# Two transformer blocks: gated mixers, routed experts, stick-breaking and gated linear attention

A Trainium2 kernel in Tile, and a series of changes to it. Each change is traced through the code, then its result is given.

The residual `X` stays in SBUF for 512 tokens in four 128-token tiles, while weights stream by DMA through rotating slots and are split into high and low parts where the products need precision. The first block mixes a gated MLP with a chunked recurrence (`hgrn`), and then routes each token to two of 32 experts, which `experts` handles in 16 pairs: gather, two up products, activation, down product, and a scatter-add by `back`. The second block runs stick-breaking attention (`sticks`), gated linear attention (`gla`) and a ReLU-squared MLP. TensorE writes PSUM banks that are handed out by tag ("acc", "h", "tr", "m" and others), and ScalarE and VectorE evacuate them. The framework derives the semaphores and slot waits from tile accesses, and `issue_after` adds ordering edges on top.

## The inputs

The reference program's inputs, by name, type and shape:

~~~text
x: float32 [1, 512, 1024]
p: float32 [1, 1, 512, 256]
g_mix: float32 [1, 1024]
w_in: float32 [1, 1024, 5120]
gm_ln_g: float32 [1, 512]
gm_ln_b: float32 [1, 512]
gm_w_sp: float32 [1, 8, 128, 128]
gm_b_sp: float32 [1, 8, 128]
w_up_a: float32 [1, 512, 1024]
hg_lb_param: float32 [2, 512]
hg_norm_g: float32 [1, 512]
w_up_b: float32 [1, 512, 1024]
w_out: float32 [1, 1024, 1024]
g_ffn: float32 [1, 1024]
w_grp: float32 [1, 1024, 4]
w_exp: float32 [1, 1024, 32]
w1: float32 [1, 32, 1024, 512]
w3: float32 [1, 32, 1024, 512]
w2: float32 [1, 32, 512, 1024]
g_ple: float32 [1, 1024]
w_pg: float32 [1, 1024, 1024]
w_ple: float32 [1, 256, 1024]
g_final: float32 [1024]
norm_mix_2: float32 [1, 1024]
w_in_2: float32 [1, 1024, 6672]
w_gate_up_2: float32 [1, 16, 512]
b_gate_up_2: float32 [1, 512]
gla_norm_2: float32 [1, 256]
w_proj_sb_2: float32 [1, 512, 1024]
w_proj_gla_2: float32 [1, 1024, 1024]
w_out_2: float32 [1, 1024, 1024]
norm_mlp_2: float32 [1, 1024]
w_ff1_2: float32 [1, 1024, 4096]
w_ff2_2: float32 [1, 4096, 1024]
norm_final_2: float32 [1024]
~~~

## The kernel

This version passes the check below. Parts that the changes do not touch are left out, as marked.

~~~python
from contextlib import ExitStack, contextmanager
from itertools import chain, cycle
import concourse.bass as bass
import concourse.tile as tile
from concourse import mybir
F32 = mybir.dt.float32
F32R = mybir.dt.float32r
BF = mybir.dt.bfloat16
I32 = mybir.dt.int32
U8 = mybir.dt.uint8
U32 = mybir.dt.uint32
AF = mybir.ActivationFunctionType
OP = mybir.AluOpType
AX = mybir.AxisListType
PSUM = bass.MemoryType.PSUM
P = 128
T = 512
NT = T // P
D = 1024
KD = D // P
EPS = 1e-6
RD = 32.0
RING = 8
TMP = 5
LA = 0
LB = 1
PLE_AT = 9
AHEAD = 9
HI0 = 2048
NEG = -3.0e38
def f32v(ap):
    return ap.bitcast(F32)
def f32r(ap):
    return ap.bitcast(F32R)
class Net:
    def __init__(self, ctx, tc):
        self.ctx, self.tc, self.nc = ctx, tc, tc.nc
        self.cst = ctx.enter_context(tc.tile_pool(name="cst", bufs=1))
        self.ps, self.kind = None, {}
        self.tanh = None
        self.parts = 1
        self.ring = ctx.enter_context(tc.tile_pool(name="ring", bufs=RING))
        self.wk = ctx.enter_context(tc.tile_pool(name="wk", bufs=2))
    def pool(self, name, bufs=1, side="left"):
        return self.tc.tile_pool(name=name, bufs=bufs, side=side, reuse_waits="tile")
    @contextmanager
    def banks(self, **kind):
        self.kind = kind or {"acc": 4, "tr": 2, "m": 2}
        self.trm = cycle(("tr", "m"))
        self.accs = cycle(("acc", "h") if "h" in kind else ("acc",))
        with self.tc.tile_pool(name="ps", bufs=1, space=PSUM, reuse_waits="tile") as self.ps:
            yield
    def bank(self, kind, name, n=1):
        return self.ps.tile([P, 512] if n == 1 else [P, n, 512], F32, tag=kind, bufs=self.kind[kind], name=name)
    def acc(self, name="acc"):
        return self.bank(next(self.accs), name)
    def trp(self, name="trp"):
        return self.bank("tr", name)
    def either(self, name):
        return self.bank(next(self.trm), name)
    def misc(self, name="misc"):
        return self.bank("m", name)
    def tmp(self, name, shape=(P, 512), dt=F32, tag="t", bufs=TMP):
        return self.wk.tile(list(shape), dt, tag=tag, bufs=bufs, name=name)
    def constants(self, a):
        nc, cst = self.nc, self.cst
        X = cst.tile([P, NT, D], F32, name="X")
        self.X = X
        pool = self.ctx.enter_context(self.pool("hs"))
        self.hs = [(pool, "h%d" % i, 1) for i in range(4)]
        self.new_hT()
        n = KD + 4 * KD + 12
        graw = cst.tile([n, P], F32, name="graw")
        nc.sync.dma_start(graw[:KD], a["g_mix"][0].rearrange("(k p) -> k p", p=P))
        self.w0 = [self.ring.tile([P, 4, 512], F32, tag="w", name="wraw") for _ in range(2)]
# ... lines 76 to 79 left out
        self.ss = cst.tile([P, NT, 4], F32, name="ss")
# ... lines 81 to 92 left out
        io = cst.tile([P, P], F32, name="io")
# ... lines 94 to 96 left out
        ident = cst.tile([P, P], F32, name="ident")
        nc.vector.tensor_scalar(ident, io, 0.0, None, op0=OP.is_equal)
        self.ident = ident
        self.graw, self.gc, self.col = graw, cst.tile([P, n], F32, name="gc"), col
        self.r1 = cst.tile([P, NT], F32, name="r1")
        self.mhalf = cst.tile([P, 16], F32, name="mhalf")
        nc.vector.memset(self.mhalf, -0.5)
    def new_hT(self):
        tiles = [slot_tile(s, F32R) for s in self.hs]
        self.hT = [Blocks(tiles, i) for i in range(2)]
# ... lines 107 to 115 left out
    def g(self, name, k):
        c = self.col[name] + k
        return self.gc[:, c:c + 1]
    def bcast_row(self, pool, name, src, n):
        t = pool.tile([P, n], F32, name=name)
        self.nc.sync.dma_start(t, bass.AP(tensor=src.tensor, offset=src.offset, ap=[[0, P], [1, n]]))
        return t
    def rpow(self, out, ms):
        n = ms.shape[1]
        self.nc.gpsimd.tensor_tensor(out, ms, self.mhalf[:, :n], op=OP.pow)
    def split(self, hi, lo, src, scale=1.0, dve=False, pool=None):
        nc = self.nc
        if dve:
# ... lines 129 to 133 left out
        else:
            nc.vector.scalar_tensor_tensor(lo, src, scale, f32v(hi), op0=OP.mult, op1=OP.subtract)
    def split3(self, parts, src, dve=False):
        nc, r = self.nc, self.tmp("r3", src.shape) if src.shape[1] == 512 else self.tmp("r3s", src.shape, tag="r3s", bufs=2)
        if dve:
# ... lines 139 to 147 left out
    def hilo(self, pool, name, k, n=T):
        return (pool.tile([P, k, n], F32R, name=name + "_h"), pool.tile([P, k, n], F32R, name=name + "_l"))
    def sumsq(self, t, n, x=None, col=0, eng=0):
# ... lines 151 to 153 left out
        jk = self.wk.tile([P, 512], BF, tag="jk", bufs=1, name="jk")
# ... lines 155 to 158 left out
    def rnorm(self, t):
        st = self.wk.tile([P, 2], F32, tag="st", bufs=8, name="st")
# ... lines 161 to 163 left out
        return st[:, 1:2]
    def step(self, gname, scale=None, dst=None, n=2):
        nc = self.nc
        hT = dst or self.hT
        xs = {}
        def go(t):
            r = (scale or self.rnorm)(t)
            for j in range(2):
                x = self.X[:, t, j * 512:(j + 1) * 512]
                if r is not None:
                    xn = self.tmp("xn")
                    if j:
                        go.ins[j] = nc.scalar.activation(xn, x, AF.Copy, scale=r).ins
                    else:
                        go.ins[j] = nc.vector.tensor_scalar(xn, x, r, None, op0=OP.mult).ins
                    x = xn
                xs[t, j] = x
            if t % n == n - 1:
                for j in range(2):
                    self.turn(gname, hT, [xs[u, j] for u in range(t - n + 1, t + 1)], t - n + 1, j)
        go.ins = [None, None]
        return go
    def turn(self, gname, hT, xs, t, j):
        n = len(xs)
        s = slice(t * P, (t + n) * P)
        m = 4 // n
        for k in range(0, 4, m):
            p = self.trp()
            for i in range(m):
                for u in range(n):
                    self.nc.tensor.transpose(p[:, (i * n + u) * P:(i * n + u + 1) * P],
                                             xs[u][:, (k + i) * P:(k + i + 1) * P], self.ident)
            for i in range(m):
                kk = 4 * j + k + i
                self.split(hT[0][:, kk, s], hT[1][:, kk, s], p[:, i * n * P:(i + 1) * n * P], self.g(gname, kk))
    def wraw(self, src, k, n):
        raw = self.ring.tile([P, k, n], F32, tag="w", name="wraw")
        self.nc.sync.dma_start(raw, src.rearrange("(k p) n -> p k n", p=P))
        return raw
    def wtile(self, src, k, n):
        return self.wsplit(self.wraw(src, k, n), k, n)
    def wsplit(self, raw, k, n, dst=None, pool=()):
        h, l = dst or [self.ring.tile([P, k, n], F32R, tag="w", name=x) for x in ("whi", "wlo")]
# ... lines 207 to 210 left out
    def mm3(self, out, lh, ll, rh, rl, start, stop, **kw):
# ... lines 212 to 214 left out
        mm(out, lhsT=ll, rhs=rh, start=False, stop=stop, **kw)
    def fm_acc(self, out, w, m, x, nk, start=True, stop=True, k0=0):
        s = slice(m * P, (m + 1) * P)
        for k in range(nk):
            self.mm3(out, w[0][:, k, s], w[1][:, k, s], x[0][:, k0 + k, :], x[1][:, k0 + k, :],
                     start and k == 0, stop and k == nk - 1)
    def tm_acc(self, out, x, t, ws, start=True, stop=True, k0=0):
        s = slice(t * P, (t + 1) * P)
        kk = [(w, k) for w in ws for k in range(w[0].shape[1])]
# ... lines 224 to 231 left out
    def th1(self, src, name="th"):
        e = self.tmp(name)
        self.tanh = self.nc.scalar.activation(e, src, AF.Tanh, scale=0.5).ins
        return e
    def proj_fm(self, wsrc, cols, hT, evac, halves=0, lead=None):
# ... lines 237 to 253 left out
        for i in range(halves, n):
            w = self.wtile(wsrc[:, c0 + i * 256:c0 + (i + 1) * 256], KD, 256)
            for m in range(2):
                p = self.acc()
                self.fm_acc(p, w, m, hT, KD)
                evac(2 * i + m, p)
    def proj_tm(self, wsrc, c0, hT, evac, loaded=None, ws=None, done=None, pool=None, lead={}):
        if ws is None:
            raws = (self.wraw(wsrc[q * 512:(q + 1) * 512, c0:c0 + 512], 4, 512) for q in range(2))
            ws = [self.wsplit(r, 4, 512, pool and [next(pool), next(pool)]) for r in (list(raws) if loaded else raws)]
        if loaded:
            loaded()
        for t in range(NT):
            p = self.acc()
            for q in range(2):
                self.tm_acc(p, hT, t, ws[q:q + 1], start=q == 0, stop=q == 1, k0=4 * q)
                if done and t and not q:
                    done(t - 1)
            evac(t, p)
            if t in lead:
                lead[t]()
def mixer1(N, a, mg):
    nc = N.nc
    w_in = a["w_in"][0]
    with ExitStack() as ctx:
# ... lines 279 to 289 left out
        for c in range(4):
# ... lines 291 to 298 left out
            raw = N.ring.tile([P, 8, 256], F32, tag="w", name="wraw")
# ... lines 300 to 318 left out
        def add(t, p):
            xs = N.X[:, t, n * 512:(n + 1) * 512]
            nc.vector.tensor_tensor(xs, p, xs, op=OP.add)
            N.sumsq(t, n)
# ... lines 323 to 326 left out
def gmlp(N, a, w_in, hT, ya):
    nc = N.nc
    with N.pool("gm") as gm:
        lng = N.bcast_row(gm, "lng", a["gm_ln_g"][0], 512)
        lnb = N.bcast_row(gm, "lnb", a["gm_ln_b"][0], 512)
        bsp = gm.tile([P, 4, P], F32, name="bsp")
# ... lines 333 to 336 left out
        wsp = gm.tile([P, 8, P], F32, name="wsp")
        nc.sync.dma_start(wsp, a["gm_w_sp"][0].rearrange("g t s -> t g s"))
        wspT = gm.tile([P, 8, P], F32, name="wspT")
# ... lines 340 to 346 left out
        v = gm.tile([P, NT, 512], F32, name="v")
        u = gm.tile([P, 4, 512], F32, name="u")
        def ev(t, p):
            nc.scalar.activation(v[:, t, :], p, AF.Gelu_apprx_tanh)
            st = N.wk.tile([P, 12], F32, tag="bn", bufs=4, name="bn")
# ... lines 352 to 359 left out
        def eu(m, p):
            nc.scalar.activation(u[:, m, :], p, AF.Gelu_apprx_tanh)
# ... lines 362 to 374 left out
def hgrn(N, a, w_in, hT, yb):
    nc = N.nc
    C = 64
    with N.pool("hg") as hg:
        rst = hg.tile([P, T], F32, name="rst")
        nc.vector.memset(rst, 1.0)
        nc.vector.memset(rst[:, 0::C], 0.0)
        ci = hg.tile([P, 64], F32, name="ci")
# ... lines 383 to 385 left out
        cm = hg.tile([P, 64], U8, name="cm")
        cmi = nc.vector.tensor_scalar(cm, ci, 0.0, None, op0=OP.is_ge)
        att = []
        for i in range(2):
            z = hg.tile([P, 4, 64], F32, name=f"att{i}")
            nc.vector.memset(z, 0.0)
            att.append(z)
        vv = hg.tile([P, NT, 512], F32, name="hv")
        G = hg.tile([P, NT, 512], F32, name="hG")
        hgn = N.bcast_row(hg, "hgn", a["hg_norm_g"][0], 512)
        ps = [N.acc() for _ in range(NT)]
        w0 = [[N.ring.tile([P, 4, 512], F32R, tag="w", name=x) for x in ("whi", "wlo")] for _ in range(2)]
# ... lines 398 to 417 left out
        lb = hg.tile([P, 32], F32, name="lb")
# ... lines 419 to 427 left out
        nc.vector.tensor_scalar(lb[:, 24:28], lb[:, 20:24], -1.0, 1.0, op0=OP.mult, op1=OP.add)
        def eg(t, p):
            s = N.th1(p, "og")
            nc.vector.scalar_tensor_tensor(G[:, t, :], s, 1.0, hgn, op0=OP.add, op1=OP.mult)
        wf, wq = {}, {}
        for hp in range(2):
# ... lines 434 to 436 left out
            for m in range(2):
# ... lines 438 to 453 left out
                eb = hg.tile([P, T], F32, tag="heb", bufs=2, name="heb")
# ... lines 455 to 457 left out
                ki = hg.tile([P, T], F32, tag="hki", bufs=2, name="hki")
# ... lines 459 to 468 left out
                ke = hg.tile([P, T], F32, tag="hke", bufs=2, name="hke")
# ... lines 470 to 472 left out
            for m in range(2):
# ... lines 474 to 477 left out
                qd = hg.tile([P, T], F32, tag="hqd", bufs=2, name="hqd")
                nc.vector.scalar_tensor_tensor(qd, s, 0.5, eb_[m], op0=OP.mult, op1=OP.mult)
                qd_.append(qd)
            S_ = []
            for m in range(2):
                h = 2 * hp + m
                p = N.trp("pat")
                for j in range(NT):
                    for i in range(2):
                        c = slice((2 * j + i) * C, (2 * j + i + 1) * C)
                        nc.tensor.matmul(p[i * 64:(i + 1) * 64, j * C:(j + 1) * C], lhsT=ki_[m][:, c], rhs=qd_[m][:, c],
                                         start=True, stop=True)
                nc.vector.copy_predicated(att[m], cm[:, None, :].to_broadcast([P, 4, 64]),
                                          p[:, :256].rearrange("p (j t) -> p j t", j=4))
                S = hg.tile([P, 7, P], F32, tag="hS", bufs=2, name="hS")
                S_.append(S)
                pd = [N.misc("pds0"), N.misc("pds1")]
                for c in range(7):
                    j, i = divmod(c, 2)
                    r = slice(i * 64, (i + 1) * 64)
                    nc.tensor.matmul(pd[i][:, j * P:(j + 1) * P], lhsT=ke_[m][r, j * P:(j + 1) * P],
                                     rhs=vv[r, j, h * P:(h + 1) * P], start=True, stop=True)
                for c in range(7):
                    j, i = divmod(c, 2)
# ... lines 502 to 505 left out
                        e = (c + 1) * C - 1
                        nc.vector.scalar_tensor_tensor(S[:, c, :], S[:, c - 1, :], eb_[m][:, e:e + 1], dsl,
                                                       op0=OP.mult, op1=OP.add)
            if hp == 0:
                N.proj_tm(w_in, 2560, hT, eg)
            for m in range(2):
                h, S = 2 * hp + m, S_[m]
                po = N.misc("po")
                for s in range(2):
                    for j in range(NT):
                        for i in range(2):
                            c = 2 * j + i
                            r = slice(i * 64, (i + 1) * 64)
                            o = po[r, j * P:(j + 1) * P]
                            if s == 0:
                                nc.tensor.matmul(o, lhsT=att[m][r, j, :], rhs=vv[r, j, h * P:(h + 1) * P],
                                                 start=j == 0, stop=c == 0, skip_group_check=True)
                            elif c > 0:
                                nc.tensor.matmul(o, lhsT=qd_[m][:, c * C:(c + 1) * C], rhs=S[:, c - 1, :],
                                                 start=False, stop=True, skip_group_check=True)
                st = hg.tile([P, 12], F32, tag="hst", bufs=4, name="hst")
                jk = hg.tile([P, P], F32, tag="jk2", bufs=2, name="jk2")
                for j in range(NT):
                    nc.scalar.activation(jk, po[:, j * P:(j + 1) * P], AF.Square, accum_out=st[:, j:j + 1])
                nc.vector.tensor_scalar(st[:, 4:8], st[:, 0:4], 1.0 / P, EPS, op0=OP.mult, op1=OP.add)
                N.rpow(st[:, 8:12], st[:, 4:8])
                y = hg.tile([P, NT, P], F32, tag="hy", bufs=2, name="hy")
                for j in range(NT):
                    nc.vector.scalar_tensor_tensor(y[:, j, :], po[:, j * P:(j + 1) * P], st[:, 8 + j:9 + j],
                                                   G[:, j, h * P:(h + 1) * P], op0=OP.mult, op1=OP.mult)
                pt = N.trp("pyb")
# ... lines 537 to 539 left out
CAP = 64
NONE = 4096
NE = 32
class Weights:
    def __init__(self, N, a, slots, runs):
        self.N, self.free, self.i, self.got = N, list(slots), 0, {}
        w1, w3, w2 = a["w1"][0], a["w3"][0], a["w2"][0]
        self.src = []
        def up(w, e):
            self.src += [w[e + i, h * 512:(h + 1) * 512, :].rearrange("(p k) n -> p k n", p=P)
                         for h in range(2) for i in range(2)]
        for e0, e1 in runs:
            up(w1, e0)
            for e in range(e0, e1, 2):
                up(w3, e)
                if e + 2 < e1:
                    up(w1, e + 2)
                if e == NE - 2:
                    self.src += [w2[e + i, :, n * 512:(n + 1) * 512].rearrange("(k p) n -> p k n", p=P)
                                 for n in range(2) for i in range(2)]
                else:
                    self.src += [w2[e + i, h * 256:(h + 1) * 256, :].rearrange("(p k) (c n) -> p (k c) n", p=P, c=2)
                                 for h in range(2) for i in range(2)]
    def fetch(self, n, i=None):
        for i in range(self.i if i is None else i, (self.i if i is None else i) + n):
            slot = self.free.pop(0)
            raw = slot_tile(slot, F32)
            self.N.nc.sync.dma_start(raw, self.src[i])
            self.got[i] = raw, slot
    def next(self):
        i, self.i = self.i, self.i + 1
        if i not in self.got:
            self.fetch(1, i)
        raw, slot = self.got.pop(i)
        self.free.append(slot)
        return raw
    def drop(self, slots):
        for s in slots:
            self.free.remove(s)
def moe(N, a, mg, mixed):
    nc, tc = N.nc, N.tc
    X = N.X
    with ExitStack() as ctx:
        ctx.enter_context(N.banks(acc=2, h=2, tr=2, m=2))
        mo = ctx.enter_context(N.pool("mo"))
        c = {"mo": mo}
        def small(name, shape, dt=F32):
            c[name] = mo.tile(list(shape), dt, name=name)
            return c[name]
        wr = small("wr", [P, KD, 36])
        nc.sync.dma_start(wr[:, :, 0:NE], a["w_exp"][0].rearrange("(k p) n -> p k n", p=P))
        nc.sync.dma_start(wr[:, :, NE:], a["w_grp"][0].rearrange("(k p) n -> p k n", p=P))
        gp = small("gp", [P, 2, 4])
        nc.sync.dma_start(gp, a["g_ffn"][0].rearrange("(h p k) -> p h k", h=2, k=4))
        nc.gpsimd.tensor_scalar(gp, gp, RD, None, op0=OP.mult)
        c["gp"] = gp.rearrange("p h k -> p (h k)")
        small("lg", [P, NT, 40])
        small("m8", [P, NT, 8])
        small("x8", [P, NT, 8])
        small("Mb", [P, NT, NE], BF)
        small("q", [P, 2, NT])
        small("e12", [P, 2, NT])
# ... lines 602 to 610 left out
        c["xd"] = ctx.enter_context(tc.tile_pool(name="xd", bufs=1, space=bass.MemoryType.DRAM)).tile([T, D], F32, name="xd")
# ... lines 612 to 634 left out
        W = Weights(N, a, first, [(0, NE)])
        H = [slot_tile(s, BF, (NT, D)) for s in N.hs[:3]]
        O = small("O", [P, 2, NT, P], BF)
        router = Router(N, mo, H, wr, c)
        def loaded():
            W.fetch(len(first))
# ... lines 641 to 657 left out
        def embed():
            W.drop(tags[1:] + ring[:4])
            next(pl.steps)
        def rest():
            next(pl.steps, 0)
            W.free += ring[:4]
# ... lines 664 to 690 left out
class Router:
    def __init__(self, N, mo, H, wr, c):
        self.N, self.mo, self.H, self.wr, self.c, self.pl = N, mo, H, wr, c, None
# ... lines 694 to 708 left out
    def parts(self, t, j):
        h = slice(j * 512, (j + 1) * 512)
        self.N.split3([x[:, t, h] for x in self.H], self.N.X[:, t, h], t == NT - 1 and j == 1)
    def tile(self, t):
        N, nc, c = self.N, self.N.nc, self.c
        if t == 0:
            self.half(0, 0)
            self.parts(0, 0)
        self.half(t, 1)
        nc.scalar.dma_start(c["xd"][t * P:(t + 1) * P, :], N.X[:, t, :])
        r = N.rnorm(t)
        if t == NT - 1:
            self.parts(t, 1)
            self.d.first((0, 1))
            self.d.first((2,))
        def st(name, n, dt=F32):
            return self.mo.tile([P, n], dt, tag=name, bufs=2, name=name)
        i32, slot, e12, q = (c[x] for x in ("i32", "slot", "e12", "q"))
        lg, m8, x8, Mb = (c[x][:, t, :] for x in ("lg", "m8", "x8", "Mb"))
        nc.vector.tensor_scalar(lg[:, :36], self.pl[:, :36], r, None, op0=OP.mult)
        i8, gs, pen, mk, j8 = st("i8", 8, U32), st("gs", 1), st("pen", 4), st("mk", NE), st("j8", 8, U32)
        nc.vector.max(m8, lg[:, 32:40])
        nc.vector.max_index(i8, m8, lg[:, 32:40])
        nc.vector.tensor_copy(gs, i8[:, 0:1])
        nc.vector.tensor_scalar(pen, i32[:, 0:4], gs, NEG, op0=OP.not_equal, op1=OP.mult)
        nc.vector.tensor_tensor(mk.rearrange("p (g e) -> p g e", g=4), lg[:, :NE].rearrange("p (g e) -> p g e", g=4),
                                pen[:, :, None].to_broadcast([P, 4, 8]), op=OP.add)
        nc.vector.max(x8, mk)
        nc.vector.max_index(j8, x8, mk)
        e = e12[:, :, t]
        nc.vector.tensor_copy(e, j8[:, 0:2])
        M1, jk, b = st("M1", NE), st("jkr", NE), st("sb", 2)
        nc.vector.tensor_scalar(M1, i32, e[:, 0:1], None, op0=OP.is_equal)
        nc.vector.scalar_tensor_tensor(Mb, i32, e[:, 1:2], M1, op0=OP.is_equal, op1=OP.add)
        pp = N.misc("pp")[:, :NE]
        for s in range(t):
            nc.tensor.matmul(pp, lhsT=c["two"], rhs=c["Mb"][:, s, :], start=s == 0, stop=False)
        nc.tensor.matmul(pp, lhsT=c["before"], rhs=Mb, start=t == 0, stop=True)
        nc.vector.tensor_scalar(b, e, 2.0 * CAP, None, op0=OP.mult)
        for i in range(2):
            nc.vector.scalar_tensor_tensor(jk, i32, e[:, i:i + 1], pp, op0=OP.is_equal, op1=OP.mult,
                                           accum_out=q[:, i, t:t + 1])
        nc.vector.scalar_tensor_tensor(b, q[:, :, t], 2.0 * CAP, b, op0=OP.is_ge, op1=OP.add)
        nc.vector.tensor_tensor(slot[:, :, t], b, q[:, :, t], op=OP.add)
        self.d.places(t, slot)
        if t < NT - 1:
            self.parts(t, 1)
        with N.tc.issue_after(self.d.last.ins):
            N.split3([c["r"][:, t, i:i + 1] for i in range(3)], r, True)
        if t < NT - 1:
            self.half(t + 1, 0)
            self.parts(t + 1, 0)
def gating(N, rt, c):
    nc = N.nc
    m8, x8, lg, gates, q, more = (c[x] for x in ("m8", "x8", "lg", "gates", "q", "more"))
    def st(name, shape, dt=F32):
        return rt.tile([P] + list(shape), dt, name=name)
# ... lines 766 to 786 left out
def slot_tile(slot, dt, shape=(4, 512)):
    pool, tag, bufs = slot
    return pool.tile([P] + list(shape), dt, tag=tag, bufs=bufs, name="w" + tag)
class Blocks:
    def __init__(self, tiles, i):
        self.tiles, self.i = tiles, i
    def __getitem__(self, at):
        p, k, s = at
        return self.tiles[k // 2][p, k % 2 * 2 + self.i, s]
def TileBlocks(tiles):
    return [TileBlock(tiles, i) for i in range(2)]
class TileBlock:
    def __init__(self, tiles, i):
        self.tiles, self.i = tiles, i
    def __getitem__(self, at):
        p, k, s = at
        return self.tiles[s.start // P][p, self.i, k, s.start % P:(s.stop - 1) % P + 1]
def spread(N, out, x, i):
    for k in range(2):
# ... lines 806 to 809 left out
        N.nc.scalar.activation(out[:, i + k, :], p, AF.Copy)
def every(k, n=4):
    return slice(k // n * n * P + k % n, (k // n + 1) * n * P, n)
class Dispatch:
    def __init__(self, N, bufs, c, pi, ts=range(NT), H=None):
        self.N, self.H, self.c, self.n, self.ps = N, H, c, 0, None
        self.pi = pi
        self.xT, self.O = bufs[pi % len(bufs)]
        self.two = len(bufs)
        sg = c["slot"]
        if pi:
            sg = N.tmp("sg", [P, 2, NT], tag="sg", bufs=2)
            N.nc.vector.tensor_scalar(sg, c["slot"], 4.0 * CAP * pi, None, op0=OP.subtract)
        for t in ts:
            self.places(t, sg)
    def places(self, t, sg):
        nc, iot = self.N.nc, self.c["iot"]
        o1 = self.c["mo"].tile([P, P], BF, tag="o1", bufs=2, name="o1")
        nc.vector.tensor_scalar(o1, iot, sg[:, 0, t:t + 1], None, op0=OP.is_equal)
        self.last = nc.vector.scalar_tensor_tensor(self.O[:, t, :], iot, sg[:, 1, t:t + 1], o1, op0=OP.is_equal,
                                                   op1=OP.add)
    def add(self, p, k, t, start=False):
        for i in range(3):
            self.mm = self.N.nc.tensor.matmul(p, lhsT=self.H[i][:, t, every(k)], rhs=self.O[:, t, :],
                                              start=start and i == 0, stop=t == NT - 1 and i == 2, skip_group_check=True)
    def out(self, p, k):
        N, nc = self.N, self.N.nc
        if k % 2:
            nc.scalar.activation(self.xT[:, k, :], p, AF.Copy, scale=self.c["gp"][:, k:k + 1])
        else:
            self.last = nc.vector.tensor_scalar(self.xT[:, k, :], p, self.c["gp"][:, k:k + 1], None, op0=OP.mult)
    def fetch(self):
        self.norm()
        N, nc, c = self.N, self.N.nc, self.c
        idx = c["mo"].tile([P, 1], I32, tag="idx", bufs=2, name="idx")
        nc.vector.tensor_scalar(idx, self.r[:, 3:4], float(NONE), None, op0=OP.add)
        self.xg = c["xg"][:, self.pi % 2, :]
        nc.gpsimd.indirect_dma_start(out=self.xg, out_offset=None, in_=c["xd"][:, :],
                                     in_offset=bass.IndirectOffsetOnAxis(ap=idx[:, 0:1], axis=0),
                                     bounds_check=T - 1, oob_is_err=False)
        return self
    def go(self):
        p = self.N.either("pxT")
        for i in range(4):
            k = self.n + i
            if self.H:
                for t in range(NT):
                    self.add(p[:, i * P:(i + 1) * P], k, t, t == 0 and i == 0)
            else:
                self.mm = self.N.nc.tensor.transpose(p[:, i * P:(i + 1) * P], self.xg[:, every(k)], self.N.ident)
        for i in range(4):
            self.out(p[:, i * P:(i + 1) * P], self.n + i)
        self.n += 4
        if self.n == KD and self.H:
            self.norm()
        return self
    def norm(self):
        N, nc = self.N, self.N.nc
        p = N.either("pr")
        for t in range(NT):
            nc.tensor.matmul(p[:, :6], lhsT=self.O[:, t, :], rhs=self.c["r"][:, t, :], start=t == 0, stop=t == NT - 1)
        r = self.c["mo"].tile([P, 4], F32, tag="rsl%d" % self.two, bufs=4, name="rsl")
        nc.vector.tensor_reduce(r[:, 2:4], p[:, :6].rearrange("p (a b) -> p a b", b=3), axis=AX.X, op=OP.add)
        nc.vector.tensor_scalar(r[:, 0:1], r[:, 2:3], 0.5, None, op0=OP.mult)
        nc.vector.tensor_tensor(r[:, 1:2], r[:, 0:1], r[:, 2:3], op=OP.mult)
        self.r = r
# ... lines 876 to 886 left out
def experts(N, bufs, c, W, p0, p1, xs=None, pa=None, then={}, H=None):
    nc, tc = N.nc, N.tc
    X = N.X
    two = len(bufs) == 2
    xs, pa = xs or [], pa or []
    def up(x, kept=False, among=None, behind=None):
        p = N.bank("h" if kept else "acc", "pa")
        x.ups, after = [], ExitStack()
        with after:
            if behind:
                after.enter_context(tc.issue_after(behind))
            for h in range(2):
                wt = [W.next() for i in range(2)]
                for k in range(4):
                    kk = 4 * h + k
                    if kk == 6 and among:
                        after.enter_context(tc.issue_after(among(x.ups[-1])))
                    nc.tensor.matmul(p[0:64], lhsT=x.xT[:, kk, :64], rhs=wt[0][:, k, :], start=kk == 0, stop=kk == 7)
                    x.ups.append(nc.tensor.matmul(p[64:128], lhsT=x.xT[:, kk, 64:], rhs=wt[1][:, k, :], start=kk == 0,
                                                  stop=kk == 7).ins)
        return p
    def back(ys, OT, pi):
        while ys:
            n, y = ys.pop(0)
            for t in range(NT):
                pc = N.either("pc")
                for i in range(2):
                    ins = nc.tensor.matmul(pc, lhsT=OT[:, t * P:(t + 1) * P], rhs=y[i], start=i == 0, stop=i == 1).ins
                x = X[:, t, n * 512:(n + 1) * 512]
                nc.vector.tensor_tensor(x, pc, x, op=OP.add)
                if pi == NE // 2 - 1:
                    N.sumsq(t, n)
        return ins
    left = []
    for pi in range(p0, p1):
        last = pi == NE // 2 - 1
        if not two:
            xs = [Dispatch(N, bufs, c, pi).fetch().go().go()]
        if not pa:
            with N.tc.issue_after(xs[0].mm.ins):
                pa.append(up(xs[0]))
        nxt = None
        if two and pi == 0:
            with N.tc.issue_after(xs[0].last.ins):
                xs.append(Dispatch(N, bufs, c, 1, H=H))
            xs[1].go()
        x = xs.pop(0)
        pa.append(up(x))
        behind = None
        if left:
            with tc.issue_after(x.ups[-1]):
                behind = back(*left.pop(0))
        if two and pi == 0:
            xs[0].go()
            c["xg"] = slot_tile(N.hs[0], F32, (2, D))
            nc.gpsimd.memset(c["xg"], 0.0)
            W.free += N.hs[1:3]
            xs.append(Dispatch(N, bufs, c, 2).fetch())
        if -1 - pi in then:
            then[-1 - pi]()
        s = N.tmp("ms")
        nc.scalar.activation(s, pa[0], AF.Tanh, scale=x.r[:, 0:1])
        nc.vector.scalar_tensor_tensor(s, s, 1.0, pa[0], op0=OP.add, op1=OP.mult)
        nc.vector.scalar_tensor_tensor(s, s, x.r[:, 1:2], pa[1], op0=OP.mult, op1=OP.mult)
        nxt = xs[1] if two and len(xs) > 1 else None
        if nxt and pi:
            with tc.issue_after(x.ups[-1]):
                behind = nxt.go().go().mm.ins
        if two and 0 < pi < NE // 2 - 3:
            xs.append(Dispatch(N, bufs, c, pi + 3).fetch())
        pt = N.either("pact")
        def turn(ins):
            with tc.issue_after(ins) if ins else ExitStack():
                for f in range(4):
                    fs = slice(f * P, (f + 1) * P) if last else every(f, 2)
                    ins = nc.tensor.transpose(pt[:, f * P:(f + 1) * P], s[:, fs], N.ident).ins
            if left:
                with tc.issue_after(ins):
                    ins = back(*left.pop(0))
            return ins
        if xs:
            pa = [up(xs[0], True, turn, behind)]
        else:
            pa = turn(None) and []
        if nxt and not pi:
            nxt.go()
        aT = N.tmp("aT").rearrange("p (f s) -> p f s", f=4)
        nc.scalar.activation(aT, pt.rearrange("p (f s) -> p f s", f=4), AF.Copy)
        if pi in then:
            then[pi]()
        if nxt and not pi:
            nxt.go()
            xs.append(Dispatch(N, bufs, c, 3).fetch())
        SG, pv = c["SG"], c["p2"][:, pi:pi + 1]
        OT = N.tmp("OT", dt=F32R)
        nc.vector.tensor_scalar(OT, SG[:, 0, :], pv, None, op0=OP.is_equal)
        nc.vector.scalar_tensor_tensor(OT, SG[:, 1, :], pv, f32v(OT), op0=OP.is_equal, op1=OP.add)
        gs = N.tmp("gsl", [P, 3], tag="gsl", bufs=2)
        for i in range(2):
            jk = N.wk.tile([P, 512], BF, tag="jk", bufs=1, name="jk")
# ... lines 987 to 991 left out
        def second(p, wt, f, i):
            nc.tensor.matmul(p[0:64], lhsT=aT[:, f, 0:64], rhs=wt[0][:, i, :], start=f == 0, stop=f == 3)
            return nc.tensor.matmul(p[64:128], lhsT=aT[:, f, 64:128], rhs=wt[1][:, i, :], start=f == 0, stop=f == 3).ins
        def gated(p, n):
            y = [N.tmp("y", dt=F32R) for i in range(2)]
            N.split(y[0], y[1], p, gs)
            ys.append((n, y))
# ... lines 999 to 1022 left out
class Ple:
    def __init__(self, N, a, slots):
        self.N, self.a = N, a
        self.steps = self.early(slots)
    def early(self, slots):
        N, a, nc = self.N, self.a, self.N.nc
        self.pw = [slot_tile(s, F32, (2, D)) for s in slots]
        praw = N.ring.tile([P, NT, 256], F32, tag="w", name="praw")
# ... lines 1031 to 1033 left out
        pT = N.ring.tile([P, 2, 2, T], F32R, tag="w", name="pT")
# ... lines 1035 to 1055 left out
    def halve(self, q):
        N = self.N
        return N.wsplit(self.raws[q], 4, 512, [slot_tile(s, F32R) for s in N.hs[2 * q:2 * q + 2]])
    def turn(self, t, j):
        self.N.turn("g_ple", self.xT, [self.N.X[:, u, j * 512:(j + 1) * 512] for u in range(t, t + 2)], t, j)
    def start(self):
# ... lines 1062 to 1103 left out
def final_scale(N, t):
# ... lines 1105 to 1107 left out
    st = N.wk.tile([P, 4], F32, tag="st4", bufs=4, name="st4")
# ... lines 1109 to 1114 left out
def mixer2(N, a, lead=None):
# ... lines 1116 to 1118 left out
    with ExitStack() as ctx:
# ... lines 1120 to 1123 left out
        gv = p2.tile([P, NT, 512], F32, name="gv")
        low = p2.tile([16, T], F32, name="low")
        fq = p2.tile([P, 2, T], F32, name="fq")
        sticks(N, a, w_in, hT, osb, gv, low, fq, bk, lead)
        ctx.enter_context(N.banks())
        with N.pool("pog", side="right") as p3:
            og = p3.tile([P, KD, T], F32, name="og")
# ... lines 1131 to 1135 left out
        with N.pool("pmx", side="right") as p5:
            mx = p5.tile([P, KD, T], F32, name="mx")
# ... lines 1138 to 1158 left out
        with N.pool("pwo", side="right") as p5:
            step = N.step("norm_mlp_2")
            out_proj(N, a["w_out_2"][0], hT, done=step,
                     pool=(p5.tile([P, 4, 512], F32R, tag="wo", bufs=4, name="wo") for _ in range(4)))
            return lambda: step(NT - 1)
FILL = ((1, 0, 1), (1, 0, 1), (1, 0, 1), (3, 1, 1))
def sticks(N, a, w_in, hT, osb, gv, low, fq, bk, lead):
    nc = N.nc
    with N.pool("sb") as sb, ExitStack() as ctx:
        v = sb.tile([P, NT, 512], F32, name="sv")
        def ev(t, p):
            nc.scalar.activation(v[:, t, :], p, AF.Copy)
        q, k, last = [], [], []
        def eq(m, p):
            x = sb.tile([P, T], F32, tag="sq", bufs=4, name="sq")
            nc.scalar.activation(x, p, AF.Copy, scale=0.125)
            q.append(x)
        def ek(m, p):
            x = sb.tile([P, T], F32, tag="sk", bufs=4, name="sk")
# ... lines 1178 to 1187 left out
        def fill():
# ... lines 1189 to 1206 left out
            yield
            w = N.wtile(w_in[:, 1536:1792], KD, 256)
            for m in range(2):
                p = N.acc()
                N.fm_acc(p, w, m, hT, KD)
                nc.scalar.activation(fq[:, m, :], p, AF.Copy, scale=float(P) ** -0.5)
                yield
        fill = fill()
        N.parts = 2
        tri = sb.tile([P, P], F32R, name="tri")
        z0 = N.tmp("z0")[:, :1]
        one = sb.tile([P, 1], F32R, name="one")
# ... lines 1219 to 1222 left out
        def pair(c):
            po = prev = None
            for tiles in ((2, 3), (1,), (0,)):
                nd, n = len(tiles), sum(T - i * P for i in tiles)
                n0 = T - tiles[0] * P
                z = N.bank("pz", "pz", 2)[:, :, :n]
                c0 = 0
                with N.tc.high_priority():
                    for i in tiles:
                        for h in range(2):
                            r = slice(h * 64, (h + 1) * 64)
                            nc.tensor.matmul(z[:, h, c0:c0 + T - i * P], lhsT=k[c][r, i * P:(i + 1) * P],
                                             rhs=q[c][r, i * P:], start=c0 == 0, stop=True, skip_group_check=True)
                        c0 += T - i * P
                e = sb.tile([P, 2, T], F32, tag="se", bufs=3, name="se")[:, :, :n]
                nc.scalar.activation(e, z, AF.Abs)
                nc.scalar.activation(e, e, AF.Exp, scale=-1.0)
                nc.scalar.activation(e, e, AF.Ln, bias=1.0)
                nc.vector.scalar_tensor_tensor(e, z, 0.0, e, op0=OP.max, op1=OP.add)
                def diag(x):
                    return x.rearrange("p h (b t) -> p h b t", t=P)[:, :, 0::2, :] if nd == 2 else x[:, :, None, :P]
# ... lines 1244 to 1246 left out
                sp = [sb.tile([P, 2, T], F32R, tag="sp" + x, bufs=2, name="sp")[:, :, :n] for x in "hl"]
# ... lines 1248 to 1251 left out
                else:
                    later = [sb.tile([P, 2, T - P], F32R, tag="sr" + x, bufs=1, name="sr")[:, :, :n - P] for x in "hl"]
                    N.split(later[0], later[1], prev, dve=True)
                    if tiles[0]:
                        nc.vector.tensor_tensor(e[:, :, P:], e[:, :, P:], prev, op=OP.add)
                for h in range(2):
                    for x in range(2):
                        nc.tensor.matmul(z[:, h, :], lhsT=tri, rhs=sp[x][:, h, :], start=False, stop=False,
                                         skip_group_check=True)
                    for x in range(2):
                        nc.tensor.matmul(z[:, h, P:n0], lhsT=one, rhs=later[x][:, h, :], start=False, stop=x == 1,
                                         skip_group_check=True)
                po = N.bank("po", "po") if po is None else po
                w = sb.tile([P, 2, T], F32, tag="sw", bufs=2, name="sw")[:, :, :n]
                nc.scalar.activation(w, z, AF.Exp)
                nc.gpsimd.affine_select(diag(w), diag(w), pattern=[[0, 2], [0, nd], [1, P]] if nd == 2 else [[0, 2], [1, P]],
                                        compare_op=OP.is_gt, fill=0.0, base=0, channel_multiplier=-1)
                c1 = n
                for i in reversed(tiles):
                    c0 = c1 - (T - i * P)
                    for h in range(2):
                        nc.tensor.matmul(po[h * 64:(h + 1) * 64, i * P:],
                                         lhsT=v[:, i, (2 * c + h) * 64:(2 * c + h + 1) * 64], rhs=w[:, h, c0:c1],
                                         start=(i == NT - 1), stop=(i == 0), skip_group_check=True)
                    c1 = c0
                prev = e[:, :, :n0]
                for _ in range(FILL[c][tiles[0]]):
                    next(fill, 0)
            N.split(osb[0][:, c, :], osb[1][:, c, :], po)
        ins = nc.scalar.preload_act_table_set("natural_log_exp_and_others")
        N.tc.keep_in_program_order(ins)
        for c in range(4):
            pair(c)
        N.parts = 1
def gla(N, a, w_in, hT, og, v, low, fq):
    nc = N.nc
    N.parts = 2
    with N.pool("gla") as gp:
        rst = gp.tile([P, T], F32, name="rst2")
        nc.gpsimd.memset(rst, 1.0)
        nc.vector.memset(rst[:, 0::P], 0.0)
        masks = gp.tile([P, 8, P], U8, name="msk")
# ... lines 1294 to 1308 left out
        sc = gp.tile([P, 2, T], F32, name="sc")
# ... lines 1310 to 1312 left out
        wgu = gp.tile([16, 512], F32, name="wgu")
        nc.sync.dma_start(wgu, a["w_gate_up_2"][0])
        nb = gp.tile([P, 4], F32, name="nbg")
        nc.vector.tensor_scalar(nb, N.gc[:, N.col["b_gate_up_2"]:N.col["b_gate_up_2"] + 4], -1.0, None, op0=OP.mult)
        for hp in range(2):
            fk = gp.tile([P, 2, T], F32, tag="fk", bufs=2, name="fk")
            y = gp.tile([P, 2, T], F32, tag="gy", bufs=1, name="gy")
            b = gp.tile([P, 2, T], F32, tag="gb", bufs=1, name="gb")
            tot = gp.tile([P, 1024], F32, tag="gt", bufs=1, name="gt")
            def eq(m, p):
                nc.scalar.activation(fq[:, m, :], p, AF.Copy, scale=float(P) ** -0.5)
            def ek(m, p):
                nc.scalar.activation(fk[:, m, :], p, AF.Copy)
            if hp:
                fq = gp.tile([P, 2, T], F32, name="fq")
# ... lines 1328 to 1380 left out
            G = gp.tile([P, NT, 512], F32, tag="gG", bufs=1, name="gG")
            def ev(t, p):
                nc.scalar.activation(v[:, t, :], p, AF.Copy)
            def eg(t, p):
                th = N.th1(p, "thg")
                nc.vector.scalar_tensor_tensor(th, th, 1.0, p, op0=OP.add, op1=OP.mult)
# ... lines 1387 to 1392 left out
            for m in range(2):
                h = 2 * hp + m
                hs = slice(m * 256, (m + 1) * 256)
                S = None
                st = gp.tile([P, 12], F32, tag="gst", bufs=4, name="gst")
                pos = []
                for c in range(NT):
# ... lines 1400 to 1406 left out
                    if c < NT - 1:
                        pd = N.misc("pds")
                        nc.tensor.matmul(pd[:, :256], lhsT=fk[:, m, cs], rhs=v[:, c, hs], start=True, stop=True)
                        Sn = gp.tile([P, 256], F32, tag="gS", bufs=4, name="gS")
# ... lines 1411 to 1415 left out
                        S = Sn
                    jk = gp.tile([P, 256], BF, tag="jk3", bufs=2, name="jk3")
# ... lines 1418 to 1429 left out
def mlp(N, a, out, lead=None):
    nc = N.nc
    X = N.X
    with ExitStack() as ctx:
        ctx.enter_context(N.banks())
        pa = ctx.enter_context(N.pool("act"))
        act = pa.tile([P, 32, T], F32, name="act")
        def ev(m, p):
            r = N.tmp("rl")
            nc.scalar.activation(r, p, AF.Relu)
            nc.vector.scalar_tensor_tensor(act[:, m, :], p, 0.0, r, op0=OP.max, op1=OP.mult)
# ... lines 1441 to 1448 left out
        for cc in steps:
            ws, hls = [], []
            for c in cc:
                ws.append(N.wtile(w2[c * 256:(c + 1) * 256, :], 2, D))
                hl = [pj.tile([P, 2, T], F32R, tag="j" + x, bufs=2, name="j" + x) for x in "hl"]
# ... lines 1454 to 1473 left out
        def mixed(loaded, done):
            out_proj(N, a["w_out"][0], mT, loaded, done)
            done(NT - 1)
# ... lines 1477 to 1482 left out
def blocks_kernel(tc, a, out):
    with ExitStack() as ctx:
        N = Net(ctx, tc)
        run_all(N, a, out[0])
_INS = ['x', 'p', 'g_mix', 'w_in', 'gm_ln_g', 'gm_ln_b', 'gm_w_sp', 'gm_b_sp', 'w_up_a', 'hg_lb_param', 'hg_norm_g', 'w_up_b', 'w_out', 'g_ffn', 'w_grp', 'w_exp', 'w1', 'w3', 'w2', 'g_ple', 'w_pg', 'w_ple', 'g_final', 'norm_mix_2', 'w_in_2', 'w_gate_up_2', 'b_gate_up_2', 'gla_norm_2', 'w_proj_sb_2', 'w_proj_gla_2', 'w_out_2', 'norm_mlp_2', 'w_ff1_2', 'w_ff2_2', 'norm_final_2']
_OUTS = [((1, 512, 1024), 'float32')]
def kernel(**inputs):
# ... lines 1490 to 1494 left out
    for name in _INS:
        v = _np.ascontiguousarray(inputs[name])
        arrays[f"in_{name}_dram"] = v
        args[name] = nc.dram_tensor(f"in_{name}_dram", v.shape, mybir.dt.from_np(v.dtype), kind="ExternalInput").ap()
    outs = []
    for i, (shape, dtype) in enumerate(_OUTS):
        outs.append(nc.dram_tensor(f"out_{i}_dram", shape, F32, kind="ExternalOutput").ap())
# ... lines 1502 to 1507 left out
~~~

## The check

Each version is built for the chip and then run in the instruction-level simulator with its race detector on. The run must end, and the outputs must be finite and agree with the reference within bounds. A version can fail by a data race (a PSUM bank conflict among them), a semaphore race, a deadlock, NaN or inf, wrong values, a read of memory that it has not written, or a refusal by the build. The simulator fills memory that was never written with NaN and refuses most reads of bytes that still belong to an earlier tile. Tile gives a tile its slot at its first write; tiles of one tag take their slots in the order in which the code first writes them, while other ready work may be reordered; a deadlock over slots is found when the kernel is built.

## Change 1, to the kernel above

~~~diff
--- before.py
+++ after.py
@@ -47,7 +47,7 @@
     def banks(self, **kind):
         self.kind = kind or {"acc": 4, "tr": 2, "m": 2}
         self.trm = cycle(("tr", "m"))
-        self.accs = cycle(("acc", "h") if "h" in kind else ("acc",))
+        self.accs = cycle(["acc"] * self.kind["acc"] + ["h"] * self.kind.get("h", 0))
         with self.tc.tile_pool(name="ps", bufs=1, space=PSUM, reuse_waits="tile") as self.ps:
             yield
     def bank(self, kind, name, n=1):
@@ -580,7 +580,7 @@
     nc, tc = N.nc, N.tc
     X = N.X
     with ExitStack() as ctx:
-        ctx.enter_context(N.banks(acc=2, h=2, tr=2, m=2))
+        ctx.enter_context(N.banks(acc=3, h=1, tr=2, m=2))
         mo = ctx.enter_context(N.pool("mo"))
         c = {"mo": mo}
         def small(name, shape, dt=F32):
@@ -931,9 +931,10 @@
                 xs.append(Dispatch(N, bufs, c, 1, H=H))
             xs[1].go()
         x = xs.pop(0)
-        pa.append(up(x))
+        if len(pa) < 2:
+            pa.append(up(x))
         behind = None
-        if left:
+        if left and not last:
             with tc.issue_after(x.ups[-1]):
                 behind = back(*left.pop(0))
         if two and pi == 0:
@@ -960,14 +961,16 @@
                 for f in range(4):
                     fs = slice(f * P, (f + 1) * P) if last else every(f, 2)
                     ins = nc.tensor.transpose(pt[:, f * P:(f + 1) * P], s[:, fs], N.ident).ins
-            if left:
+            while left:
                 with tc.issue_after(ins):
                     ins = back(*left.pop(0))
             return ins
         if xs:
             pa = [up(xs[0], True, turn, behind)]
+            if two and pi == NE // 2 - 2:
+                pa.append(up(xs[0]))
         else:
-            pa = turn(None) and []
+            pa = turn(ins if last and two else None) and []
         if nxt and not pi:
             nxt.go()
         aT = N.tmp("aT").rearrange("p (f s) -> p f s", f=4)
~~~

The change gives the banks pool three "acc" and one "h" bank, cycles acc() over them in proportion, computes the last expert pair's second up product one iteration early, and empties left inside turn. Two things are to be checked: whether W.next() hands that early up(xs[0]) the w3 tiles of the last pair, and whether the single "h" bank is free of readers when the next kept pa is written.

With `[(0, NE)]`, `src` ends in four-tile groups: w3[28:30], w1[30:32], w2[28:30], w3[30:32], w2[30:32]. `next()` hands them out in that order. At `pi` 14 `up(x)` takes the first group and `up(xs[0], True, turn, behind)` the second, so the added `pa.append(up(xs[0]))` gets w2[28:30] instead of w3. That would spoil values, but only in a kernel that runs.

The "h" bank is rewritten by the kept `up` after the tanh and the `scalar_tensor_tensor` that read the old `pa[0]`. Neither waits for the new product, so this place holds.

Tag "t" has `TMP = 5` slots. At `pi` 15 `if left and not last` skips `back`, so pair 14's `OT` and two `y` tiles for each of two column halves fill all five. `s = N.tmp("ms")` waits for a slot. The slots go free only after `back`, whose matmuls stand in `issue_after(ins)` behind the transposes, and the transposes read `s`. The circle is closed, and the build meets it first.

Verdict: it deadlocks.

Result: the version deadlocked.

~~~text
DeadlockException: Deadlock detected!
Tile ms_8748 (needed by I-8749, InstActivation from kernel.py::949) is waiting for a slot of tag 't' of pool 'wk' (bufs=5); all of that tag's slots are held by OT_8609, y_8640, y_8641, y_8648, y_8649.
Tile wm0_8841 (needed by I-8842, InstDMACopy from kernel.py::567) is waiting for a slot of tag 'm0' of pool 'mg' (bufs=1); all of that tag's slots are held by wm0_8800.
Tile wm1_8843 (needed by I-8844, InstDMACopy from kernel.py::567) is waiting for a slot of tag 'm1' of pool 'mg' (bufs=1); all of that tag's slots are held by wm1_8802.
If the tiles on a line above must be live at the same time, raise bufs= for their tag or give some of them another tag.
  line 1505, in kernel: with tile.TileContext(nc) as tc:
~~~

## Change 2, to the kernel above

~~~diff
--- before.py
+++ after.py
@@ -830,14 +830,14 @@
                                                    op1=OP.add)
     def add(self, p, k, t, start=False):
         for i in range(3):
-            self.mm = self.N.nc.tensor.matmul(p, lhsT=self.H[i][:, t, every(k)], rhs=self.O[:, t, :],
+            self.mm = self.N.nc.tensor.matmul(p, lhsT=self.H[i][:, t, k * P:(k + 1) * P], rhs=self.O[:, t, :],
                                               start=start and i == 0, stop=t == NT - 1 and i == 2, skip_group_check=True)
     def out(self, p, k):
         N, nc = self.N, self.N.nc
         if k % 2:
-            nc.scalar.activation(self.xT[:, k, :], p, AF.Copy, scale=self.c["gp"][:, k:k + 1])
+            nc.scalar.activation(self.xT[:, k, :], p, AF.Copy, scale=N.g("g_ffn", k))
         else:
-            self.last = nc.vector.tensor_scalar(self.xT[:, k, :], p, self.c["gp"][:, k:k + 1], None, op0=OP.mult)
+            self.last = nc.vector.tensor_scalar(self.xT[:, k, :], p, N.g("g_ffn", k), None, op0=OP.mult)
     def fetch(self):
         self.norm()
         N, nc, c = self.N, self.N.nc, self.c
~~~

The change makes Dispatch.add pick contiguous columns of H for block k in place of the strided every(k), and makes Dispatch.out scale by N.g("g_ffn", k) in place of c["gp"]. Two things are to be checked: whether each partition of xT[:, k, :] holds the feature that Weights loads there from w1 and w3, and whether out applies the matching gain to blocks transposed from xg.

`Weights` lays out w1 and w3 by `rearrange("(p k) n -> p k n", p=P)` over 512 rows, so partition p of block kk = 4h + k holds row 512h + 4p + k. `every(k)` starts at column `k // n * n * P + k % n` and steps 4, which picks the same feature. The new slice `k * P:(k + 1) * P` puts feature 128k + p there. For k = 1, p = 1 the matmul multiplies feature 129 by weight row 5. Every dispatch that goes through `H`, pairs 0 and 1, contracts unmatched features.

Blocks from `xg` are still transposed with `self.xg[:, every(k)]`, so partition 1 of block 1 holds feature 5. `c["gp"]`, loaded by "(h p k) -> p h k", follows that layout. `N.g` does not: `turn` applies `self.g(gname, kk)` to a contiguous 128-column block, so column 1, partition 1 is the gain of feature 129.

Pairs 2 to 15 thus scale features by other features' gains. Shapes and waits are unchanged, so the kernel builds, ends, and adds wrong expert outputs to `X`.

Verdict: it gives wrong values.

Result: the version gave wrong values.

~~~text
output 0 (1, 512, 1024): relative error 2.589e-01 (under 2e-2 is asked for); farthest at (0, 0, 47): -15.147051811218262 for 13.357131958007812
~~~

## Change 3, to the kernel above

~~~diff
--- before.py
+++ after.py
@@ -506,29 +506,25 @@
                         e = (c + 1) * C - 1
                         nc.vector.scalar_tensor_tensor(S[:, c, :], S[:, c - 1, :], eb_[m][:, e:e + 1], dsl,
                                                        op0=OP.mult, op1=OP.add)
-            if hp == 0:
-                N.proj_tm(w_in, 2560, hT, eg)
-            for m in range(2):
-                h, S = 2 * hp + m, S_[m]
                 po = N.misc("po")
-                for s in range(2):
-                    for j in range(NT):
-                        for i in range(2):
-                            c = 2 * j + i
-                            r = slice(i * 64, (i + 1) * 64)
-                            o = po[r, j * P:(j + 1) * P]
-                            if s == 0:
-                                nc.tensor.matmul(o, lhsT=att[m][r, j, :], rhs=vv[r, j, h * P:(h + 1) * P],
-                                                 start=j == 0, stop=c == 0, skip_group_check=True)
-                            elif c > 0:
-                                nc.tensor.matmul(o, lhsT=qd_[m][:, c * C:(c + 1) * C], rhs=S[:, c - 1, :],
-                                                 start=False, stop=True, skip_group_check=True)
+                for j in range(NT):
+                    for i in range(2):
+                        c = 2 * j + i
+                        r = slice(i * 64, (i + 1) * 64)
+                        o = po[r, j * P:(j + 1) * P]
+                        nc.tensor.matmul(o, lhsT=att[m][r, j, :], rhs=vv[r, j, h * P:(h + 1) * P],
+                                         start=True, stop=(c == 0))
+                        if c > 0:
+                            nc.tensor.matmul(o, lhsT=qd_[m][:, c * C:(c + 1) * C], rhs=S[:, c - 1, :],
+                                             start=False, stop=True)
                 st = hg.tile([P, 12], F32, tag="hst", bufs=4, name="hst")
                 jk = hg.tile([P, P], F32, tag="jk2", bufs=2, name="jk2")
                 for j in range(NT):
                     nc.scalar.activation(jk, po[:, j * P:(j + 1) * P], AF.Square, accum_out=st[:, j:j + 1])
                 nc.vector.tensor_scalar(st[:, 4:8], st[:, 0:4], 1.0 / P, EPS, op0=OP.mult, op1=OP.add)
                 N.rpow(st[:, 8:12], st[:, 4:8])
+                if hp == 0 and m == 0:
+                    N.proj_tm(w_in, 2560, hT, eg)
                 y = hg.tile([P, NT, P], F32, tag="hy", bufs=2, name="hy")
                 for j in range(NT):
                     nc.vector.scalar_tensor_tensor(y[:, j, :], po[:, j * P:(j + 1) * P], st[:, 8 + j:9 + j],
~~~

The change computes po inside the loop that builds S, with each region's att and qd matmuls adjacent and a start on every region, and moves the gate projection after the first rpow. Two things are to be checked: whether no start=True matmul clears po's written-bits between a region's two matmuls, and whether proj_tm can fill G while po holds its "m" bank until y reads both.

Each `o` covers 64 partitions, two quadrants, and 128 columns of one bank. The Trainium skill's page "PSUM — Partial Sum Buffer" says that a group's opening matmul clears the written-bits of the whole bank in the quadrants it writes, and leaves the data. All these matmuls write one bank of one tile and keep code order. For (j, i) the `att` matmul opens and the `qd` matmul follows on the same region, so it adds. Chunk (j, 1 - i) lies in the other two quadrants, and (j + 1, i) opens only after region (j, i) has both terms. Region c = 0 has one matmul, which stops itself.

By the default of `banks`, "m" has two banks. `po` takes one after `pds0` and `pds1`, whose readers build `S` and stand earlier. `proj_tm` takes "acc" banks, ring tiles and "t" tiles, never "m", and `eg` writes all of `G` before the first `y` in code order.

`y` needs only `po`, `st` and `G`, so `po` is released. The next head's `pds1` may wait for it, but nothing that `y` needs waits for that head.

Verdict: it passes the check.

Result: the version passed the check.

## Change 4, to the kernel above

~~~diff
--- before.py
+++ after.py
@@ -47,7 +47,7 @@
     def banks(self, **kind):
         self.kind = kind or {"acc": 4, "tr": 2, "m": 2}
         self.trm = cycle(("tr", "m"))
-        self.accs = cycle(("acc", "h") if "h" in kind else ("acc",))
+        self.accs = cycle(["acc"] * self.kind["acc"] + ["h"] * self.kind.get("h", 0))
         with self.tc.tile_pool(name="ps", bufs=1, space=PSUM, reuse_waits="tile") as self.ps:
             yield
     def bank(self, kind, name, n=1):
@@ -551,9 +551,12 @@
         for e0, e1 in runs:
             up(w1, e0)
             for e in range(e0, e1, 2):
-                up(w3, e)
+                if e1 - e0 == 2 or e < NE - 2:
+                    up(w3, e)
                 if e + 2 < e1:
                     up(w1, e + 2)
+                    if e + 2 == NE - 2:
+                        up(w3, e + 2)
                 if e == NE - 2:
                     self.src += [w2[e + i, :, n * 512:(n + 1) * 512].rearrange("(k p) n -> p k n", p=P)
                                  for n in range(2) for i in range(2)]
@@ -580,7 +583,7 @@
     nc, tc = N.nc, N.tc
     X = N.X
     with ExitStack() as ctx:
-        ctx.enter_context(N.banks(acc=2, h=2, tr=2, m=2))
+        ctx.enter_context(N.banks(acc=3, h=1, tr=2, m=2))
         mo = ctx.enter_context(N.pool("mo"))
         c = {"mo": mo}
         def small(name, shape, dt=F32):
~~~

The change cycles acc() in proportion to bank counts, gives moe three "acc" banks and one "h" bank, and lists the last pair's w3 tiles before the previous pair's w2 tiles in Weights. Two things are to be checked: whether experts calls W.next() in the order in which src now lists the tiles, and whether one "h" bank suffices for the kept pa across consecutive iterations.

`src` holds four tiles to a group, and pair j takes w3, w1 of pair j + 1, then w2. The new conditions move one group: at e = 28 they list w3[28:30] as tiles 172 to 175, w1[30:32] as 176 to 179, w3[30:32] as 180 to 183 and w2[28:30] as 184 to 187; e = 30 lists only w2[30:32], 188 to 191.

`experts` is untouched. At `pi` 14 `up(x)` takes 172 to 175 and the kept `up(xs[0], True, turn, behind)` takes 176 to 179, both as meant. The down product through `second` comes next and takes 180 to 183, which now hold w3[30:32]. At `pi` 15 `pa.append(up(x))` takes 184 to 187, which hold w2[28:30]. All tiles have shape (4, 512), so nothing refuses them.

The kept `pa` is read by the tanh and one `scalar_tensor_tensor` of the next iteration, both before that iteration's kept `up`, and neither waits for it. One "h" bank suffices, so the kernel ends, with pair 14's down product and pair 15's second up product made from the wrong weights.

Verdict: it gives wrong values.

Result: the version gave wrong values.

~~~text
output 0 (1, 512, 1024): relative error 2.796e-01 (under 2e-2 is asked for); farthest at (0, 249, 734): -23.512287139892578 for 0.8799375295639038
~~~

## Change 5, to the kernel above

~~~diff
--- before.py
+++ after.py
@@ -47,7 +47,7 @@
     def banks(self, **kind):
         self.kind = kind or {"acc": 4, "tr": 2, "m": 2}
         self.trm = cycle(("tr", "m"))
-        self.accs = cycle(("acc", "h") if "h" in kind else ("acc",))
+        self.accs = cycle(["acc"] * self.kind["acc"] + ["h"] * self.kind.get("h", 0))
         with self.tc.tile_pool(name="ps", bufs=1, space=PSUM, reuse_waits="tile") as self.ps:
             yield
     def bank(self, kind, name, n=1):
@@ -551,9 +551,12 @@
         for e0, e1 in runs:
             up(w1, e0)
             for e in range(e0, e1, 2):
-                up(w3, e)
+                if e1 - e0 == 2 or e < NE - 2:
+                    up(w3, e)
                 if e + 2 < e1:
                     up(w1, e + 2)
+                    if e + 2 == NE - 2:
+                        up(w3, e + 2)
                 if e == NE - 2:
                     self.src += [w2[e + i, :, n * 512:(n + 1) * 512].rearrange("(k p) n -> p k n", p=P)
                                  for n in range(2) for i in range(2)]
@@ -580,7 +583,7 @@
     nc, tc = N.nc, N.tc
     X = N.X
     with ExitStack() as ctx:
-        ctx.enter_context(N.banks(acc=2, h=2, tr=2, m=2))
+        ctx.enter_context(N.banks(acc=3, h=1, tr=2, m=2))
         mo = ctx.enter_context(N.pool("mo"))
         c = {"mo": mo}
         def small(name, shape, dt=F32):
@@ -931,9 +934,10 @@
                 xs.append(Dispatch(N, bufs, c, 1, H=H))
             xs[1].go()
         x = xs.pop(0)
-        pa.append(up(x))
+        if len(pa) < 2:
+            pa.append(up(x))
         behind = None
-        if left:
+        if left and not last:
             with tc.issue_after(x.ups[-1]):
                 behind = back(*left.pop(0))
         if two and pi == 0:
@@ -960,14 +964,16 @@
                 for f in range(4):
                     fs = slice(f * P, (f + 1) * P) if last else every(f, 2)
                     ins = nc.tensor.transpose(pt[:, f * P:(f + 1) * P], s[:, fs], N.ident).ins
-            if left:
+            while left:
                 with tc.issue_after(ins):
                     ins = back(*left.pop(0))
             return ins
         if xs:
             pa = [up(xs[0], True, turn, behind)]
+            if two and pi == NE // 2 - 2:
+                pa.append(up(xs[0]))
         else:
-            pa = turn(None) and []
+            pa = turn(ins if last and two else None) and []
         if nxt and not pi:
             nxt.go()
         aT = N.tmp("aT").rearrange("p (f s) -> p f s", f=4)
~~~

The change computes the last expert pair's second up product one iteration early, reorders Weights.src for that pair, drains left inside turn, and splits the banks as three "acc" and one "h". Two things are to be checked: whether src lists tiles in the order of the W.next() calls through the last two iterations, and whether the early pa[1] can hold an "acc" bank until the last pair reads it.

At e = 28 `src` now lists w3[28:30], w1[30:32], w3[30:32], w2[28:30], and at e = 30 only w2[30:32]. At `pi` 14 the calls are `up(x)`, the kept `up`, the added `pa.append(up(xs[0]))`, then the down product; at `pi` 15 `len(pa) < 2` is false, so only the down product is left. Order and count agree.

Of three "acc" banks, pair 14's own `pa[1]` takes one and the early product another. The early one's reader is the last `scalar_tensor_tensor` into `s` at `pi` 15, and no further `up` asks for a bank. The bank can be held, provided `s` can be written.

`s = N.tmp("ms")` uses tag "t", `TMP = 5` slots. `if left and not last` skips `back` at `pi` 15, so pair 14's `OT` and its four `y` tiles, two per column half, hold all five. They are freed by `back`, called for them at `pi` 15 in `turn`, under `issue_after(ins)` behind the transposes. Those transposes read `s`, and `s` waits for one of the five slots: no instruction of the circle can start.

Verdict: it deadlocks.

Result: the version deadlocked.

~~~text
DeadlockException: Deadlock detected!
Tile ms_8748 (needed by I-8749, InstActivation from kernel.py::952) is waiting for a slot of tag 't' of pool 'wk' (bufs=5); all of that tag's slots are held by OT_8609, y_8640, y_8641, y_8648, y_8649.
Tile wm0_8841 (needed by I-8842, InstDMACopy from kernel.py::570) is waiting for a slot of tag 'm0' of pool 'mg' (bufs=1); all of that tag's slots are held by wm0_8800.
Tile wm1_8843 (needed by I-8844, InstDMACopy from kernel.py::570) is waiting for a slot of tag 'm1' of pool 'mg' (bufs=1); all of that tag's slots are held by wm1_8802.
If the tiles on a line above must be live at the same time, raise bufs= for their tag or give some of them another tag.
  line 1508, in kernel: with tile.TileContext(nc) as tc:
~~~

## Change 6, to the kernel above

~~~diff
--- before.py
+++ after.py
@@ -1226,13 +1226,11 @@
                 nd, n = len(tiles), sum(T - i * P for i in tiles)
                 n0 = T - tiles[0] * P
                 z = N.bank("pz", "pz", 2)[:, :, :n]
-                c0 = 0
-                with N.tc.high_priority():
+                for h in range(2):
+                    r, c0 = slice(h * 64, (h + 1) * 64), 0
                     for i in tiles:
-                        for h in range(2):
-                            r = slice(h * 64, (h + 1) * 64)
-                            nc.tensor.matmul(z[:, h, c0:c0 + T - i * P], lhsT=k[c][r, i * P:(i + 1) * P],
-                                             rhs=q[c][r, i * P:], start=c0 == 0, stop=True, skip_group_check=True)
+                        nc.tensor.matmul(z[:, h, c0:c0 + T - i * P], lhsT=k[c][r, i * P:(i + 1) * P], rhs=q[c][r, i * P:],
+                                         start=c0 == 0, stop=True, skip_group_check=True)
                         c0 += T - i * P
                 e = sb.tile([P, 2, T], F32, tag="se", bufs=3, name="se")[:, :, :n]
                 nc.scalar.activation(e, z, AF.Abs)
@@ -1266,14 +1264,14 @@
                 nc.scalar.activation(w, z, AF.Exp)
                 nc.gpsimd.affine_select(diag(w), diag(w), pattern=[[0, 2], [0, nd], [1, P]] if nd == 2 else [[0, 2], [1, P]],
                                         compare_op=OP.is_gt, fill=0.0, base=0, channel_multiplier=-1)
-                c1 = n
-                for i in reversed(tiles):
-                    c0 = c1 - (T - i * P)
-                    for h in range(2):
+                for h in range(2):
+                    c1 = n
+                    for i in reversed(tiles):
+                        c0 = c1 - (T - i * P)
                         nc.tensor.matmul(po[h * 64:(h + 1) * 64, i * P:],
                                          lhsT=v[:, i, (2 * c + h) * 64:(2 * c + h + 1) * 64], rhs=w[:, h, c0:c1],
                                          start=(i == NT - 1), stop=(i == 0), skip_group_check=True)
-                    c1 = c0
+                        c1 = c0
                 prev = e[:, :, :n0]
                 for _ in range(FILL[c][tiles[0]]):
                     next(fill, 0)
~~~

The change makes the head loop the outer one for the score matmuls into z and the value matmuls into po, and removes the high_priority block around the former. Two things are to be checked: whether in each bank of z and each half of po the start=True matmul still precedes the others, and whether z and the fill() projections obtain their banks without that priority.

`N.bank("pz", "pz", 2)` gives each head its own 512-column bank of `z`. With `c0` reset per head, tiles (2, 3) write columns 0:256 with `start=c0 == 0`, then 256:384 without, and single tiles write once. For `po`, `c1 = n` is reset per head: i = 3 reads `w[:, h, 256:384]` and starts, i = 2 reads 0:256, and i = 1 and 0 come in later groups. Head 1's start writes partitions 64 to 127. By the Trainium skill's page "PSUM — Partial Sum Buffer", a start clears bits only in the quadrants it writes, so head 0's bits in partitions 0 to 63 stay. In each bank and half the start is still first.

`z` takes tag "pz", `po` takes "po", and the printed projection in `fill` takes "acc" through `N.acc()`. Removing `high_priority` removes a rank among ready instructions and no dependency. A later `z` waits for the reads and matmuls of the earlier one whose slot it takes, up to its `Exp` into `w`, and none of these waits for a later `z`. The count of `next(fill, 0)` calls is unchanged, so every bank is granted.

Verdict: it passes the check.

Result: the version passed the check.
